# A change to a kernel

A Trainium2 kernel in raw Bass for eight cores. Each change is traced through the code before it is run; then its result is given, and at the end why.

## The inputs

From the reference program:

~~~python
D_MODEL = 1024
BATCH = 8
SEQ = 2048
DEPTH = 2
N_MIXERS = 4
GROUP_WIDTH = D_MODEL // N_MIXERS
D_MIX = N_MIXERS * GROUP_WIDTH
CONV_WIDTH = 31
POOL_WINDOWS = (2, 4, 8, 16)
POOL_GROUP = GROUP_WIDTH // len(POOL_WINDOWS)
SGU_HEADS = 4
SGU_HEAD_DIM = GROUP_WIDTH // SGU_HEADS
SGU_CHUNK = 128
ATT_HEADS = 4
HEAD_DIM = GROUP_WIDTH // ATT_HEADS
KV_DIM = HEAD_DIM
ROPE_DIM = HEAD_DIM // 4
ROPE_THETA = 500000.0
CMP_BLOCK = 32
CMP_STRIDE = 16
SLC_BLOCK = 64
N_SELECT = 8
N_LOCAL = 2
WINDOW = 512
Q_BLOCK = 128
N_BRANCH = 3
D_FF = 4 * D_MODEL
NORM_EPS = 1e-6
NEG_INF = -1e30
FORCE_SCORE = 1e9
IN_WIDTHS = (GROUP_WIDTH, GROUP_WIDTH, GROUP_WIDTH, GROUP_WIDTH, GROUP_WIDTH, ATT_HEADS * HEAD_DIM, KV_DIM, KV_DIM, KV_DIM, KV_DIM, KV_DIM, KV_DIM, ATT_HEADS * N_BRANCH)
D_IN = 5 * GROUP_WIDTH + ATT_HEADS * HEAD_DIM + 6 * KV_DIM + ATT_HEADS * N_BRANCH
def setup_inputs(seed: int = 0) -> dict:
    key = jax.random.key(seed)
    keys = iter(jax.random.split(key, 32))
    f32 = jnp.float32
    L = DEPTH
    def nrm(shape, scale):
        return jax.random.normal(next(keys), shape, f32) * scale
    def gain(shape):
        return 1.0 + nrm(shape, 0.05)
    x = jax.random.normal(next(keys), (BATCH, SEQ, D_MODEL), f32)
    positions = jnp.arange(SEQ, dtype=jnp.int32)[None, :] + jax.random.randint(next(keys), (BATCH, 1), 0, 4096, dtype=jnp.int32)
    return {
        'x': x,
        'positions': positions,
        'pre_mix_norm': gain((L, D_MODEL)),
        'post_mix_norm': gain((L, D_MODEL)),
        'pre_ffn_norm': gain((L, D_MODEL)),
        'post_ffn_norm': gain((L, D_MODEL)),
        'w_in': nrm((L, D_MODEL, D_IN), D_MODEL ** -0.5),
        'conv_w': nrm((L, CONV_WIDTH, GROUP_WIDTH), CONV_WIDTH ** -0.5),
        'conv_b': nrm((L, GROUP_WIDTH), 0.02),
        'conv_ln_g': gain((L, GROUP_WIDTH)),
        'conv_ln_b': nrm((L, GROUP_WIDTH), 0.02),
        'pool_w': nrm((L, len(POOL_WINDOWS), POOL_GROUP, POOL_GROUP), POOL_GROUP ** -0.5),
        'pool_scale': 1.0 + nrm((L, GROUP_WIDTH), 0.1),
        'sgu_ln_g': gain((L, GROUP_WIDTH)),
        'sgu_ln_b': nrm((L, GROUP_WIDTH), 0.02),
        'sgu_w': nrm((L, SGU_HEADS, SGU_CHUNK, SGU_CHUNK), SGU_CHUNK ** -0.5),
        'sgu_b': 1.0 + nrm((L, SGU_HEADS, SGU_CHUNK), 0.05),
        'cmp_k_pe': nrm((L, CMP_BLOCK, KV_DIM), 0.1),
        'cmp_k_w1': nrm((L, CMP_BLOCK * KV_DIM, KV_DIM), (CMP_BLOCK * KV_DIM) ** -0.5),
        'cmp_k_w2': nrm((L, KV_DIM, KV_DIM), KV_DIM ** -0.5),
        'cmp_v_pe': nrm((L, CMP_BLOCK, KV_DIM), 0.1),
        'cmp_v_w1': nrm((L, CMP_BLOCK * KV_DIM, KV_DIM), (CMP_BLOCK * KV_DIM) ** -0.5),
        'cmp_v_w2': nrm((L, KV_DIM, KV_DIM), KV_DIM ** -0.5),
        'w_out': nrm((L, D_MIX, D_MODEL), D_MIX ** -0.5),
        'ffn_w1': nrm((L, D_MODEL, D_FF), D_MODEL ** -0.5),
        'ffn_w2': nrm((L, D_FF, D_MODEL), D_FF ** -0.5),
    }
~~~

## The kernel

This version passes the check below. Parts that the changes do not touch are left out, as marked.

~~~python
import math
import numpy as np
from contextlib import ExitStack
import concourse.bass as bass
import concourse.mybir as mybir
from concourse.bass_utils import run_bass_kernel_spmd
F32 = mybir.dt.float32
BF16 = mybir.dt.bfloat16
I32 = mybir.dt.int32
AF = mybir.ActivationFunctionType
ALU = mybir.AluOpType
AX = mybir.AxisListType
S = 2048
D = 1024
NG = 4
DIN = 1932
DFF = 4096
L = 2
NU = L * NG
NEG = -30000.0
EPS = 1e-6
SCALE = 0.125
TWO_PI = 2.0 * math.pi
class Signal:
    def __init__(self, sem, values, by):
        self.sem = sem
        self.values = values
        self.by = by
        self.count = 0
    def inc(self, *event):
        self.count += self.by
        self.values[event] = self.count
        return self.sem, self.by
    def at(self, *event):
        return self.sem, self.values.get(event, self.by)
    def last(self):
        return self.sem, self.count
class Queue:
    def __init__(self, engine):
        self.engine = engine
        self.seen = {}
    def wait_ge(self, sem, value):
        if self.seen.get(id(sem), 0) < value:
            self.seen[id(sem)] = value
            self.engine.wait_ge(sem, value)
def merged(*threads):
    heads = [[next(t), t] for t in threads]
    while heads:
        head = min(heads, key=lambda h: h[0])
        try:
            head[0] = next(head[1])
        except StopIteration:
            heads.remove(head)
def host_consts():
# ... lines 55 to 77 left out
    c["c_invpool"] = np.concatenate([1.0 / win, (1.0 / cnt).reshape(128, 32)], axis=1).astype(np.float32)
    return c
CONST_SHAPES = {
    "c_ident": [128, 128], "c_ebig": [32, S], "c_overlap": [128, 33], "c_sel": [128, 512],
    "c_invf": [8], "c_invpool": [128, 34],
}
PARAM_SHAPES = {
# ... lines 85 to 90 left out
FEAT_COLS = [256, 0, 384, 128, 1536, 512, 768, 640, 896]
FEATS = [("gate", 0), ("val", 0), ("gate", 1), ("val", 1), ("kvc", 0), ("pool", 0), ("u", 0), ("pool", 1), ("u", 1)]
NF = len(FEATS)
PIECES = [("A", 3), ("A", 3), ("B", 3), ("B", 3), ("feat", 1), ("feat", 3), ("feat", 5), ("feat", 7), ("feat", 8),
          ("hid", 0), ("out", 6), ("out", 6), ("out", 7), ("out", 7)]
NPIECE = len(PIECES)
NWM = 4
NWS = 4
NPT = 6
LAG = 3
N1 = 2
def steps_of(g):
    out = []
    i0 = 4 * g
    for br in (1, 0):
        for hp in range(2):
            for kt in range(0 if br == 0 else max(0, i0 - 4), i0 + 4):
                for h in (2 * hp, 2 * hp + 1):
                    out.append((br, hp, h, kt, max(kt, i0), i0 + 3 if br == 0 else min(kt + 4, i0 + 3)))
    return out
STEPS = [steps_of(g) for g in range(NG)]
FIRST = [sum(len(STEPS[v % NG]) for v in range(u)) for u in range(NU + 1)]
LAST = [{(s[0], s[1]): n for n, s in enumerate(st)} for st in STEPS]
def masked(s):
    br, _, _, kt, qlo, qhi = s
    return qlo == kt, br == 1 and qhi == kt + 4
class Plan:
    def __init__(self, rows):
        t = 0.0
        self.begin, self.end = {}, {}
        for name, cost in rows:
            if name is not None:
                self.begin[name] = t
                self.end[name] = t + cost
            t += cost
        for k in self.begin:
            self.begin[k] /= t
            self.end[k] /= t
def mixer_plan(g):
    ns = len(STEPS[g])
    rows = [(("hT", i), 0.6) for i in range(4)] + [(None, 2.5)]
    rows += [(("A", i), 1.3) for i in range(4)] + [(("B", i), 1.35) for i in range(4)]
    rows += [(("feat", n), 1.75) for n in range(5)] + [(("qk", k), 0.6) for k in range(3)]
    rows += [(("feat", n), 1.75) for n in range(5, 9)] + [(None, 1.0), (("hid", 0), 4.0), (None, 1.5), (("cw2", 0), 0.3), (None, 3.0), (("ckT", 0), 0.1), (None, 1.5)]
    rows += [(("cq", h), 0.3) for h in range(4)] + [(None, 2.0)] + [(("cp", h), 0.4) for h in range(4)] + [(None, 3.0)]
    rows += [(("conv", 0), 7.0), (("conv", 1), 7.0), (None, 1.5), (("stat", 0), 0.5), (("stat", 1), 0.5)]
    rows += [(("pool", 0), 0.3), (("pool", 1), 0.3), (None, 1.5), (("sgu", 0), 1.7), (("sgu", 1), 1.7), (("sel", 0), 0.4), (None, 1.0)]
    rows += [(("s", n), 0.6) for n in range(ns + LAG)]
    rows += [(None, 4.0), (("ot", 0), 0.6), (None, 1.0)]
    rows += [(("out", n), 1.75) for n in range(8)]
    rows += [(None, 5.0)] + [(("hT2", i), 0.6) for i in range(4)] + [(None, 2.0)]
    return Plan(rows)
MIX = [mixer_plan(g) for g in range(NG)]
FFN = Plan([(None, 4.0)] + [(("w1", n), 1.73) for n in range(32)] + [(("w2", n), 0.865) for n in range(64)])
def mt(u, name, k, after=0):
    p = MIX[u % NG]
    return u - 0.12 + (p.end[name, k] + 1e-4 * after if after else p.begin[name, k])
def nt(u, k, after=0):
    return mt(u - 1, "s", k, after) if u else -0.8 + 1e-3 * k + 1e-4 * after
def ft(v, name, k, after=0):
    return v + 1 + (FFN.end[name, k] + 1e-4 * after if after else FFN.begin[name, k])
def build_program(tables):
    nc = bass.Bass("TRN2", target_bir_lowering=False)
    def din(name, shape, dt=F32):
        return nc.dram_tensor(name, list(shape), dt, kind="ExternalInput").ap()
    x_d = din("x", [S, D])
    pos_d = din("positions", [128, 17], I32)
    P = {n: din(n, s) for n, s in PARAM_SHAPES.items()}
    C = {n: din(n, s) for n, s in CONST_SHAPES.items()}
    out_d = nc.dram_tensor("out", [S, D], F32, kind="ExternalOutput").ap()
    x1_d = nc.dram_tensor("x1_d", [L, S, D], F32, kind="Internal").ap()
    x2_d = nc.dram_tensor("x2_d", [S, D], F32, kind="Internal").ap()
    with ExitStack() as st:
        def sb(name, shape, dt=F32):
            return st.enter_context(nc.sbuf_tensor(name, list(shape), dt))
        def signal(name, by=1):
            return Signal(st.enter_context(nc.semaphore(name)), tables.setdefault(name, {}), by)
        def dma_signal(name):
            return signal(name, 16)
        ps = st.enter_context(nc.psum_tensor("ps", [128, 8, 512], F32))
        psb = ps[:].rearrange("p b n -> p (b n)").bitcast(BF16).rearrange("p (b n) -> p b n", b=8)
        xm = sb("xm", [128, 4, D])
        xf = sb("xf", [128, 4, D])
        hT = sb("hT", [128, 8, 512], BF16)
        hT2 = sb("hT2", [128, 8, 512], BF16)
        hn = sb("hn", [128, 4, D], BF16)
        fT = sb("fT", [128, 32, 512], BF16)
        ws = sb("ws", [128, NWS, 2048], BF16)
        wm = sb("wm", [128, NWM, 2048], BF16)
        yb = sb("yb", [128, 4, 512])
        junk = sb("junk", [128, 512], BF16)
        wpk = sb("wpk", [128, 8, 8, 32], BF16)
        RG = sb("RG", [128, 8 * 540], BF16)
        gT = sb("gT", [128, 2, 544], BF16)
        kslc = sb("kslc", [128, S], BF16)
        kwin = sb("kwin", [128, S], BF16)
        vaug = sb("vaug", [128, 16, 2, 65], BF16)
        qx = sb("qx", [128, 4, 512], BF16)
        selB = sb("selB", [128, 16, 32], BF16)
        PT = sb("PT", [128, NPT, 512], BF16)
        oacc = sb("oacc", [128, 4, 256])
        convoT = sb("convoT", [128, 2, 512], BF16)
        mixedT = sb("mixedT", [128, 2, 512], BF16)
        uT = sb("uT", [128, 2, 512], BF16)
        nsaT = sb("nsaT", [128, 2, 512], BF16)
        vtok = sb("vtok", [128, 4, 256], BF16)
        kvcT = sb("kvcT", [128, 528], BF16)
# ... lines 198 to 226 left out
        bns = sb("bns", [128, 4, 8])
        gth = sb("gth", [128, 4, 12])
        gsig = sb("gsig", [128, 4, 12])
        imp = sb("imp", [128, 4, 32])
        top8 = sb("top8", [128, 4, 8])
        selb = sb("selb", [128, 4, 32], BF16)
        cden = sb("cden", [128, 3, 4, 4])
        hden = sb("hden", [128, 2, 2, 4])
        epsb = sb("epsb", [128, 1])
        ctmp = sb("ctmp", [128, 2, 16])
        G = RG[:].rearrange("p (c t) -> p c t", c=8)
        nconv = RG[:, 2048:4096].bitcast(F32).rearrange("p (n t) -> p n t", n=2)
        nsab = RG[:, 0:1024].rearrange("p (i c) -> p i c", i=4)
        tv = oacc
        PTflat = PT[:].rearrange("p n t -> p (n t)")
        rtmp = PTflat[:, 0:1536].bitcast(F32).rearrange("p (i a h d) -> p i a h d", i=4, a=2, h=6)
        qr = PTflat[:, 1536:3072].rearrange("p (i c) -> p i c", i=4)
        chb = PTflat[:, 0:2048].rearrange("p (n t) -> p n t", n=4)
        itmp = tmpA[:, 2, 0:512].rearrange("p (h t j) -> p h t j", h=4, t=4)
        hnf = hT[:].rearrange("p c t -> p (c t)").rearrange("p (i d) -> p i d", i=4)
        otmp = RG[:, 1024:2048].bitcast(F32).rearrange("p (h t d) -> p h t d", h=2, t=4)
        cosT, sinT, nsinT = trig[:, 0], trig[:, 1], trig[:, 2]
        invwin, invcnt = invp[:, 0:2], invp[:, 2:34].rearrange("p (c t) -> p c t", c=2)
        sgub = kwin[64:65, 0:512]
        sgub4 = sgub.rearrange("p (h t) -> p h t", h=4)
        const_in = dma_signal("const_in")
        ident_in = dma_signal("ident_in")
        mask_in = dma_signal("mask_in")
        param_in = dma_signal("param_in")
        wpk_in = dma_signal("wpk_in")
        bc_in = dma_signal("bc_in")
        post_in = [dma_signal(f"post_in{n}") for n in range(2)]
        wm_in = [dma_signal(f"wm_in{n}") for n in range(NWM)]
        ws_in = [dma_signal(f"ws_in{n}") for n in range(NWS)]
        xm_in = [dma_signal(f"xm_in{n}") for n in range(4)]
        xf_in = [dma_signal(f"xf_in{n}") for n in range(4)]
        x1_out = [dma_signal(f"x1_out{n}") for n in range(4)]
        x2_out = [dma_signal(f"x2_out{n}") for n in range(4)]
        gcopy = [dma_signal(f"gcopy{ch}") for ch in range(2)]
        pe_hn = signal("pe_hn")
        pe_tok = signal("pe_tok")
        pe_feat = signal("pe_feat")
        pe_qk = signal("pe_qk")
        pe_cmp = signal("pe_cmp")
        pe_cq = signal("pe_cq")
        pe_cp = signal("pe_cp")
        pe_conv = signal("pe_conv")
        pe_stat = signal("pe_stat")
        pe_pool = signal("pe_pool")
        pe_sgu = signal("pe_sgu")
        pe_sel = signal("pe_sel")
        pe_s = signal("pe_s")
        pe_pv = signal("pe_pv")
        pe_ot = signal("pe_ot")
        pe_out = signal("pe_out")
        pe_w1 = signal("pe_w1")
        pe_w2 = signal("pe_w2")
        act_sin = signal("act_sin")
        act_ss = signal("act_ss")
        act_std = signal("act_std")
        act_hT = signal("act_hT")
        act_tok = signal("act_tok")
        act_feat = signal("act_feat")
        act_q = signal("act_q")
        act_hid = signal("act_hid")
        act_pc = signal("act_pc")
        act_conv = signal("act_conv")
        act_pool = signal("act_pool")
        act_p = signal("act_p")
# ... lines 296 to 298 left out
        act_sy = signal("act_sy")
        dve_const = signal("dve_const")
        dve_ang = signal("dve_ang")
        dve_step = signal("dve_step")
        dve_fstep = signal("dve_fstep")
        dve_hn = signal("dve_hn")
        dve_hT = signal("dve_hT")
        dve_rope = signal("dve_rope")
        dve_bn = signal("dve_bn")
        dve_vtok = signal("dve_vtok")
        dve_gate = signal("dve_gate")
        dve_feat = signal("dve_feat")
        dve_mixed = signal("dve_mixed")
        dve_qk = signal("dve_qk")
        dve_cmp = signal("dve_cmp")
        dve_conv = signal("dve_conv")
        dve_sgu = signal("dve_sgu")
        dve_imp = signal("dve_imp")
        dve_sel = signal("dve_sel")
        dve_o = signal("dve_o")
        dve_oacc = signal("dve_oacc")
        dve_nT = signal("dve_nT")
        dve_x = signal("dve_x")
        dve_f = signal("dve_f")
        dve_x2 = signal("dve_x2")
        pool_sguw = signal("pool_sguw")
        pool_pc = signal("pool_pc")
        pool_ln = signal("pool_ln")
        pool_step = signal("pool_step")
        pool_p = signal("pool_p")
        T, A, V, G_ = nc.tensor, nc.scalar, nc.vector, nc.gpsimd
        def rows(u, i):
            t0 = (4 * (u % NG) + i) * 128
            return slice(t0, t0 + 128)
        def sync_program():
            q = Queue(nc.sync)
            dma = nc.sync.dma_start
            def load_x(u, i, what):
                if what == "n1":
                    if u == 1:
                        q.wait_ge(*dve_hn.at(0, "mix", i))
                    elif u:
                        q.wait_ge(*x1_out[i].at(u - 2))
                elif u < NU - 1:
                    q.wait_ge(*dve_hn.at(u + 1, "mix", i))
                else:
                    q.wait_ge(*x1_out[i].at(u - 1))
                if u >= NG:
                    q.wait_ge(*x2_out[i].at(u - NG))
                src = x_d if u < NG else x2_d
                dma(out=xm[:, i, :], in_=src[rows(u, i), :]).then_inc(*xm_in[i].inc(what, u))
            def mixer():
                yield -1.0
                for i in range(4):
                    load_x(0, i, "n1")
                dma(out=posi[:], in_=pos_d).then_inc(*const_in.inc())
                dma(out=invf[:], in_=C["c_invf"].partition_broadcast(128)).then_inc(*const_in.inc())
                dma(out=cols[:].rearrange("p l c -> p (l c)"), in_=P["p_cols"]).then_inc(*const_in.inc())
                dma(out=invp[:], in_=C["c_invpool"]).then_inc(*const_in.inc("all"))
                dma(out=bc[:].rearrange("p a c -> p (a c)"), in_=P["sgu_ln"][0].partition_broadcast(128)).then_inc(*bc_in.inc(0))
                for w in range(2):
                    dma(out=gpost[:, w, :], in_=P["post"][0, w].partition_broadcast(128)).then_inc(*post_in[w].inc(0))
                for u in range(NU):
                    g = u % NG
                    for ch in range(2):
                        yield mt(u, "feat", 2 * ch + 1, 3)
                        q.wait_ge(*dve_feat.at(u, 2 * ch + 1))
                        if u:
                            q.wait_ge(*pe_conv.at(u - 1, 1))
                            q.wait_ge(*dve_conv.at(u - 1, "out"))
                            q.wait_ge(*pe_ot.at(u - 1))
                        for s in range(4):
                            for b in range(4):
                                dma(out=G[32 * s:32 * s + 32, 4 * ch + b, :], in_=gT[32 * b:32 * b + 32, ch, s:s + 540]).then_inc(*gcopy[ch].inc(u))
                    if u == NG - 1:
                        yield mt(u, "feat", 4)
                        q.wait_ge(*dve_vtok.at(NG - 1, 3))
                        dma(out=bc[:].rearrange("p a c -> p (a c)"), in_=P["sgu_ln"][1].partition_broadcast(128)).then_inc(*bc_in.inc(1))
                    if u < NU - 1:
                        yield mt(u, "cq", 0)
                        for i in range(4):
                            load_x(u + 1, i, "n1")
                    yield mt(u, "s", N1 + 18, 5)
                    for i in range(4):
                        load_x(u, i, "res")
                    for i in range(4):
                        yield mt(u, "out", 2 * i + 1, 6)
                        q.wait_ge(*dve_x.at(u, i))
                        dma(out=x1_d[u // NG, rows(u, i), :], in_=xm[:, i, :]).then_inc(*x1_out[i].inc(u))
                    if u == NG - 1:
                        dma(out=gpost[:, 0, :], in_=P["post"][1, 0].partition_broadcast(128)).then_inc(*post_in[0].inc(1))
            def feed():
                for v in range(NU):
                    for i in range(4):
                        yield ft(v, "w2", 8 + 4 * i)
                        if v:
                            q.wait_ge(*x2_out[i].at(v - 1))
                        q.wait_ge(*x1_out[i].at(v))
                        dma(out=xf[:, i, :], in_=x1_d[v // NG, rows(v, i), :]).then_inc(*xf_in[i].inc(v))
                    for i in range(4):
                        yield ft(v, "w2", 63, 8 + i)
                        q.wait_ge(*dve_x2.at(v, i))
                        dst = x2_d if v < NG else out_d
                        dma(out=dst[rows(v, i), :], in_=xf[:, i, :]).then_inc(*x2_out[i].inc(v))
                    if v == NG - 1:
                        yield ft(v, "w2", 63, 20)
                        dma(out=gpost[:, 1, :], in_=P["post"][1, 1].partition_broadcast(128)).then_inc(*post_in[1].inc(1))
            merged(mixer(), feed())
            for n in range(4):
                q.wait_ge(*x2_out[n].last())
                q.wait_ge(*x1_out[n].last())
        def pool_program():
            q = Queue(nc.gpsimd)
            dma = nc.gpsimd.dma_start
            def load_wm(u, k):
                n = NPIECE * u + k
                l = u // NG
                if n >= NWM:
                    uu, kk = divmod(n - NWM, NPIECE)
                    name, j = PIECES[kk]
                    if name in ("A", "B"):
                        q.wait_ge(*pe_tok.at(uu, name, j))
                    elif name == "feat":
                        q.wait_ge(*pe_feat.at(uu, j))
                    elif name == "hid":
                        q.wait_ge(*pe_cmp.at(uu, "hid"))
                    else:
                        q.wait_ge(*pe_out.at(uu, j))
                slot = wm[:, n % NWM, :]
                if k < 2:
                    t = dma(out=slot[:, 0:1536], in_=P["w_a"][l, k])
                elif k < 4:
                    t = dma(out=slot[:, 0:1584], in_=P["w_b"][l, k - 2])
                elif k < 8:
                    t = dma(out=slot, in_=P["w_feat"][l, k - 4])
                elif k < 9:
                    t = dma(out=slot[:, 0:1024], in_=P["w_feat"][l, 4, :, 0:1024])
                elif k < 10:
                    t = dma(out=slot, in_=P["cmp_w1"][l])
                else:
                    t = dma(out=slot, in_=P["w_out"][l, k - 10])
                t.then_inc(*wm_in[n % NWM].inc(u, k))
            def wm_time(u, k):
                n = NPIECE * u + k
                if n < NWM:
                    return -1.0
                uu, kk = divmod(n - NWM, NPIECE)
                return mt(uu, *PIECES[kk], 1)
            def layer(l):
                dma(out=wpk[:].rearrange("p g a m -> p (g a m)"), in_=P["conv_pk"][l]).then_inc(*wpk_in.inc())
                dma(out=poolw[:].rearrange("p c m -> p (c m)"), in_=P["pool_wd"][l]).then_inc(*wpk_in.inc())
                dma(out=sguwT[:].rearrange("p h t -> p (h t)"), in_=P["sgu_wT"][l]).then_inc(*wpk_in.inc())
                dma(out=sgub, in_=P["sgu_b"][l:l + 1]).then_inc(*wpk_in.inc(l))
                q.wait_ge(*wpk_in.at(l))
                G_.affine_select(out=sguwT[:], in_=sguwT[:], pattern=[[0, 4], [1, 128]], compare_op=ALU.is_ge,
                                 fill=0.0, base=0, channel_multiplier=-1).then_inc(*pool_sguw.inc(l))
            def newton(x, y, t, name, steps=(0, 1, 2)):
                for k in steps:
                    if k:
                        q.wait_ge(*pool_step.last())
                    G_.tensor_tensor(t, y, y, op=ALU.mult).then_inc(*pool_step.inc())
                    q.wait_ge(*pool_step.last())
                    G_.tensor_tensor(t, t, x, op=ALU.mult).then_inc(*pool_step.inc())
                    q.wait_ge(*pool_step.last())
                    G_.tensor_scalar(t, t, -0.5, 1.5, op0=ALU.mult, op1=ALU.add).then_inc(*pool_step.inc())
                    q.wait_ge(*pool_step.last())
                    G_.tensor_tensor(y, y, t, op=ALU.mult).then_inc(*(pool_step.inc() if k < 2 else pool_ln.inc(*name)))
            def mixer():
                yield -1.0
                dma(out=identb[:], in_=C["c_ident"]).then_inc(*ident_in.inc())
                for k in range(NWM):
                    load_wm(0, k)
                q.wait_ge(*dve_bn.at(0, "n1"))
                newton(ssm[:, 0, :], nx[:, 0], nx[:, 1], (0, "n1"))
                q.wait_ge(*dve_const.at("zeros"))
                dma(out=kslc[64:96, :], in_=C["c_ebig"]).then_inc(*mask_in.inc())
                dma(out=vcmp[:, 64:97], in_=C["c_overlap"]).then_inc(*mask_in.inc())
                dma(out=selB[:].rearrange("p i j -> p (i j)"), in_=C["c_sel"]).then_inc(*mask_in.inc("all"))
                dma(out=peT[:].rearrange("p l k -> p (l k)"), in_=P["cmp_pe"].rearrange("p l k -> p (l k)")).then_inc(*param_in.inc())
                dma(out=w2kv[:], in_=P["cmp_w2"]).then_inc(*param_in.inc("all"))
                layer(0)
                for u in range(NU):
                    g = u % NG
                    pieces = list(range(NWM if u == 0 else 0, NPIECE))
                    todo = [("load", k, wm_time(u, k)) for k in pieces]
                    todo += [("pc", h, mt(u, "cq", h, 3)) for h in range(4)]
                    todo += [("p", n, mt(u, "s", n, 3)) for n, s in enumerate(STEPS[g]) if any(masked(s))]
                    todo += [("v", 0, mt(u, "B", 3, 4))] + [("conv", k, mt(u, "s", 3 + 4 * k, 4)) for k in range(3)]
                    if u < NU - 1:
                        todo.append(("n1", 0, nt(u + 1, N1 + 9, 2)))
                    if u == NG:
                        todo.append(("wpk", 0, mt(u - 1, "sgu", 1, 1)))
                    for what, k, t in sorted(todo, key=lambda e: e[2]):
                        yield t
                        if what == "load":
                            load_wm(u, k)
                        elif what == "wpk":
                            q.wait_ge(*pe_conv.at(u - 1, 1))
                            q.wait_ge(*pe_sgu.at(u - 1, 1))
                            layer(1)
                        elif what == "v":
                            q.wait_ge(*dve_bn.at(u, "v"))
                            newton(bns[:, :, 7], nv[:, 0], nv[:, 1], (u, "v"))
                        elif what == "conv":
                            q.wait_ge(*dve_conv.at(u, "seed"))
                            newton(tmpA[:, 3, 0:512], nconv[:, 0], nconv[:, 1], (u, "conv"), (k,))
                        elif what == "n1":
                            q.wait_ge(*dve_bn.at(u + 1, "n1"))
                            newton(ssm[:, 0, :], nx[:, 0], nx[:, 1], (u + 1, "n1"))
                        elif what == "pc":
                            pt = PT[0:32 * g + 32, k, :]
                            q.wait_ge(*act_pc.at(u, k))
                            G_.affine_select(out=pt, in_=pt, pattern=[[1, 512]], compare_op=ALU.is_ge, fill=0.0,
                                             base=g * 512 - 15, channel_multiplier=-16).then_inc(*pool_pc.inc(u, k))
                        else:
                            N = FIRST[u] + k
                            _, _, _, kt, qlo, qhi = STEPS[g][k]
                            diag, edge = masked(STEPS[g][k])
                            q.wait_ge(*act_p.at(N))
                            t = None
                            if diag:
                                pt = PT[:, N % NPT, 0:128]
                                t = G_.affine_select(out=pt, in_=pt, pattern=[[1, 128]], compare_op=ALU.is_ge, fill=0.0, base=0, channel_multiplier=-1)
                            if edge:
                                pt = PT[:, N % NPT, (qhi - qlo) * 128:(qhi - qlo + 1) * 128]
                                t = G_.affine_select(out=pt, in_=pt, pattern=[[-1, 128]], compare_op=ALU.is_ge, fill=0.0, base=-1, channel_multiplier=1)
                            t.then_inc(*pool_p.inc(N))
            def feed():
                for v in range(NU):
                    for k in range(32):
                        n = 32 * v + k
                        if n < NWS:
                            yield -0.5
                        else:
                            vv, kk = divmod(n - NWS, 32)
                            if kk < 16:
                                yield ft(vv, "w1", 2 * kk + 1, 1)
                                q.wait_ge(*pe_w1.at(vv, 2 * kk + 1))
                            else:
                                yield ft(vv, "w2", 4 * (kk - 16) + 3, 1)
                                q.wait_ge(*pe_w2.at(vv, 4 * (kk - 16) + 3))
                        src = P["ffn_w1"][v // NG, k] if k < 16 else P["ffn_w2"][v // NG, k - 16]
                        dma(out=ws[:, n % NWS, :], in_=src).then_inc(*ws_in[n % NWS].inc(v, k))
            merged(mixer(), feed())
        def pe_program():
            q = Queue(nc.tensor)
            def wait_wm(u, k):
                q.wait_ge(*wm_in[(NPIECE * u + k) % NWM].at(u, k))
            def piece(u, k):
                return wm[:, (NPIECE * u + k) % NWM, :]
            def mixer():
                for u in range(NU):
                    l, g = divmod(u, NG)
                    for i in range(4):
                        yield mt(u, "hT", i)
                        if u == 0:
                            q.wait_ge(*ident_in.at())
                        else:
                            q.wait_ge(*dve_hT.at(u - 1, "ffn"))
                            q.wait_ge(*act_hT.at(u - 1, "ffn"))
                        q.wait_ge(*dve_hn.at(u, "mix", i))
                        for c in range(8):
                            t = T.transpose(psb[:, c // 2, (c % 2) * 512 + i * 128:(c % 2) * 512 + (i + 1) * 128],
                                            hn[:, i, c * 128:(c + 1) * 128], identb[:])
                        t.then_inc(*pe_hn.inc(u, "mix", i))
                    for n, (name, wid) in enumerate((("A", 384), ("B", 396))):
                        for i in range(4):
                            yield mt(u, name, i)
                            if n == 0:
                                q.wait_ge(*dve_hT.at(u, "mix"))
                                q.wait_ge(*act_hT.at(u, "mix"))
                            else:
                                q.wait_ge(*dve_rope.at(u, i))
                            for c in range(8):
                                if c % 4 == 0:
# ... lines 574 to 635 left out
                    for a in range(2):
                        t = T.matmul(ps[r0:r0 + 32, 3, 64 * a:64 * a + 64], lhsT=hid[:, a, :], rhs=w2kv[:, l, a, :], start=True, stop=True)
                    t.then_inc(*pe_cmp.inc(u, "w2"))
                    yield mt(u, "ckT", 0)
                    q.wait_ge(*act_feat.at(u, 8))
# ... lines 641 to 696 left out
                    def scores(n):
                        br, _, h, kt, qlo, qhi = steps[n]
                        N = FIRST[u] + n
# ... lines 700 to 710 left out
                    def values(n):
                        br, hp, h, kt, qlo, qhi = steps[n]
                        N = FIRST[u] + n
# ... lines 714 to 742 left out
                    for n in range(8):
                        yield mt(u, "out", n)
                        i, dh = divmod(n, 2)
                        bank = 2 * (i % 2) + dh
                        q.wait_ge(*dve_nT.at(u))
                        q.wait_ge(*dve_conv.at(u, "out"))
                        if i >= 2:
                            q.wait_ge(*dve_x.at(u, i - 2))
                        wait_wm(u, 10 + 2 * dh)
                        wait_wm(u, 11 + 2 * dh)
                        for c in range(8):
                            src, cc = mix[c]
                            w = piece(u, 10 + 2 * dh + c // 4)[:, (c % 4) * 512:(c % 4 + 1) * 512]
                            t = T.matmul(ps[:, bank, :], lhsT=src[:, cc, i * 128:(i + 1) * 128], rhs=w, start=(c == 0), stop=(c == 7))
                        t.then_inc(*pe_out.inc(u, n))
                    for i in range(4):
                        yield mt(u, "hT2", i)
                        q.wait_ge(*dve_x.at(u, 3))
                        q.wait_ge(*dve_hn.at(u, "ffn", i))
                        for c in range(8):
                            t = T.transpose(psb[:, c // 2, (c % 2) * 512 + i * 128:(c % 2) * 512 + (i + 1) * 128],
                                            hnf[:, i, c * 128:(c + 1) * 128], identb[:])
                        t.then_inc(*pe_hn.inc(u, "ffn", i))
            def feed():
                for v in range(NU):
                    for n in range(32):
                        yield ft(v, "w1", n)
                        q.wait_ge(*dve_hT.at(v, "ffn"))
                        q.wait_ge(*act_hT.at(v, "ffn"))
                        if n >= 4:
                            q.wait_ge(*act_relu.at(v, n - 4))
                        elif v:
                            q.wait_ge(*dve_x2.at(v - 1, n))
                        slot = (32 * v + n // 2) % NWS
                        q.wait_ge(*ws_in[slot].at(v, n // 2))
                        for c in range(8):
                            w = ws[:, slot, c * 256 + (n % 2) * 128:c * 256 + (n % 2 + 1) * 128]
                            t = T.matmul(ps[:, 4 + n % 4, :], lhsT=w, rhs=hT2[:, c, :], start=(c == 0), stop=(c == 7))
                        t.then_inc(*pe_w1.inc(v, n))
                    for n in range(64):
                        yield ft(v, "w2", n)
                        j, ti = divmod(n, 4)
                        dh, s8 = divmod(j, 8)
                        slot = (32 * v + 16 + j) % NWS
                        q.wait_ge(*ws_in[slot].at(v, 16 + j))
                        q.wait_ge(*dve_f.at(v, 4 * s8 + 3))
                        if s8 == 0:
                            if dh:
                                q.wait_ge(*act_y.at(v, 0, ti))
                            else:
                                q.wait_ge(*act_relu.at(v, 28 + ti))
                        for c in range(4):
                            t = T.matmul(ps[:, 4 + ti, :], lhsT=fT[:, s8 * 4 + c, ti * 128:(ti + 1) * 128], rhs=ws[:, slot, c * 512:(c + 1) * 512],
                                         start=(s8 == 0 and c == 0), stop=(s8 == 7 and c == 3))
                        t.then_inc(*pe_w2.inc(v, n))
            merged(mixer(), feed())
        def act_program():
            q = Queue(nc.scalar)
            def std(u, which, i):
                w = ("mix", "y", "ffn").index(which)
                q.wait_ge(*act_ss.at(u, which, i))
                A.activation(out=stm[:, w, i:i + 1], in_=ssm[:, w, i:i + 1], func=AF.Sqrt, bias=epsb[:, 0:1]).then_inc(*act_std.inc(u, which, i))
            def squares(u, i):
                if u:
                    q.wait_ge(*pe_hn.at(u - 1, "mix", i))
                    q.wait_ge(*pool_ln.at(u - 1, "n1"))
                q.wait_ge(*xm_in[i].at("n1", u))
                A.activation(out=hn[:, i, :], in_=xm[:, i, :], func=AF.Square, scale=1.0 / 32, accum_out=ssm[:, 0, i:i + 1]).then_inc(*act_ss.inc(u, "mix", i))
            def mixer():
                yield -0.9
                for i in range(4):
                    squares(0, i)
                q.wait_ge(*dve_const.at("zeros"))
                q.wait_ge(*dve_ang.at("ang"))
                A.activation(out=trig[:, 0:2].rearrange("p a i j -> p (a i j)"), in_=tmpA[:, 0, 0:272], func=AF.Sin).then_inc(*act_sin.inc())
                for u in range(NU):
                    l, g = divmod(u, NG)
                    yield mt(u, "hT", 3, 1)
                    q.wait_ge(*const_in.at("all"))
# ... lines 822 to 896 left out
                    for n, (br, hp, h, kt, qlo, qhi) in enumerate(STEPS[g]):
                        N = FIRST[u] + n
                        ncol = (qhi - qlo + 1) * 128
                        if u < NU - 1 and N1 <= n < N1 + 8 and n % 2 == 0:
                            yield nt(u + 1, n, 1)
                            squares(u + 1, (n - N1) // 2)
# ... lines 903 to 931 left out
                    if u:
                        q.wait_ge(*pe_w1.at(u - 1, 31))
                    for c in (2, 3, 6, 7):
                        t = A.activation(out=hT2[:, c, :], in_=psb[:, c // 2, (c % 2) * 512:(c % 2 + 1) * 512], func=AF.Identity, scale=cols[:, l, 8 + c:9 + c])
                    t.then_inc(*act_hT.inc(u, "ffn"))
            def ffn_squares(u, i):
                q.wait_ge(*dve_x.at(u, i))
                q.wait_ge(*act_ss.at(u, "y", i))
                A.activation(out=hnf[:, i, :], in_=xm[:, i, :], func=AF.Square, scale=1.0 / 32, accum_out=ssm[:, 2, i:i + 1]).then_inc(*act_ss.inc(u, "ffn", i))
                std(u, "ffn", i)
            def feed():
                for v in range(NU):
                    for n in range(32):
                        yield ft(v, "w1", n, 1)
                        q.wait_ge(*pe_w1.at(v, n))
                        if n >= 4:
                            q.wait_ge(*dve_f.at(v, n - 4))
                        elif v:
                            q.wait_ge(*dve_x2.at(v - 1, n))
                        A.activation(out=yb[:, n % 4, :], in_=ps[:, 4 + n % 4, :], func=AF.Relu).then_inc(*act_relu.inc(v, n))
                    for dh in range(2):
                        for ti in range(4):
                            n = 32 * dh + 28 + ti
                            yield ft(v, "w2", n, 1)
                            q.wait_ge(*pe_w2.at(v, n))
                            if dh == 0:
                                q.wait_ge(*dve_f.at(v, 28 + ti))
                                A.copy(yb[:, ti, :], ps[:, 4 + ti, :])
                            q.wait_ge(*act_y.last())
                            A.activation(out=junk[:], in_=ps[:, 4 + ti, :], func=AF.Square, scale=1.0 / 32, accum_out=ssf[:, ti, dh:dh + 1]).then_inc(*act_y.inc(v, dh, ti))
                            if dh:
                                q.wait_ge(*act_y.at(v, 1, ti))
                                A.activation(out=stf[:, ti:ti + 1], in_=ssf[:, ti, 0:1], func=AF.Identity, bias=ssf[:, ti, 1:2]).then_inc(*act_sy.inc(v, ti, 0))
                                q.wait_ge(*act_sy.at(v, ti, 0))
                                A.activation(out=stf[:, ti:ti + 1], in_=stf[:, ti:ti + 1], func=AF.Sqrt, bias=epsb[:, 0:1]).then_inc(*act_sy.inc(v, ti, 1))
            merged(mixer(), feed())
        def dve_program():
            q = Queue(nc.vector)
            def step(t):
                return t.then_inc(*dve_step.inc())
            def after():
                q.wait_ge(*dve_step.last())
# ... lines 974 to 1015 left out
            def rotate(x, o, r, cs, sn, ns):
                step(V.tensor_tensor(r[0], x, cs, op=ALU.mult))
                V.tensor_tensor(r[1][..., 0, :], x[..., 1, :], ns, op=ALU.mult)
                return step(V.tensor_tensor(r[1][..., 1, :], x[..., 0, :], sn, op=ALU.mult))
            def norm(u, which, i):
                w = ("mix", "y", "ffn").index(which)
                q.wait_ge(*act_std.at(u, which, i))
                step(V.reciprocal(rsm[:, w, i:i + 1], stm[:, w, i:i + 1]))
                after()
            def guess(x, y):
                step(V.tensor_scalar(y.bitcast(I32), x.bitcast(I32), 1, None, op0=ALU.logical_shift_right))
                after()
                return V.tensor_scalar(y.bitcast(I32), y.bitcast(I32), -1.0, float(0x5F3759DF), op0=ALU.mult, op1=ALU.add)
            def n1_guess(u):
                for i in range(4):
                    q.wait_ge(*act_ss.at(u, "mix", i))
                if u:
                    q.wait_ge(*dve_hn.at(u - 1, "mix", 3))
                step(V.tensor_scalar(ssm[:, 0, :], ssm[:, 0, :], EPS, None, op0=ALU.add))
                after()
                guess(ssm[:, 0, :], nx[:, 0]).then_inc(*dve_bn.inc(u, "n1"))
            def n1_scale(u, i):
                q.wait_ge(*pool_ln.at(u, "n1"))
                V.tensor_scalar(hn[:, i, :], xm[:, i, :], nx[:, 0, i:i + 1], None, op0=ALU.mult).then_inc(*dve_hn.inc(u, "mix", i))
            def early(u, n):
                if u < NU - 1:
                    if n == N1 + 9:
                        yield nt(u + 1, n, 1)
                        n1_guess(u + 1)
                    elif N1 + 14 <= n < N1 + 18:
                        yield nt(u + 1, n, 1)
                        n1_scale(u + 1, n - N1 - 14)
            def mixer():
                yield -1.0
                start()
                n1_guess(0)
                for i in range(4):
                    n1_scale(0, i)
                for u in range(NU):
                    l, g = divmod(u, NG)
                    last_pv = FIRST[u] - 1
                    yield mt(u, "hT", 0)
# ... lines 1058 to 1188 left out
                    yield mt(u, "cw2", 0, 1)
                    q.wait_ge(*pe_cmp.at(u, "w2"))
                    q.wait_ge(*mask_in.at("all"))
                    if u:
# ... lines 1193 to 1260 left out
                    def conv_scale():
                        q.wait_ge(*pool_ln.at(u, "conv"))
                        q.wait_ge(*dve_conv.at(u, "seed"))
                        step(V.tensor_tensor(hf, hf, nconv[:, 0].unsqueeze(1).to_broadcast([128, 2, 512]), op=ALU.mult))
                        after()
                        for ch in range(2):
                            t = V.tensor_scalar(tmpA[:, ch, 0:512], tmpA[:, ch, 0:512], lnh[:, l, ch:ch + 1], lnh[:, l, 2 + ch:3 + ch], op0=ALU.mult, op1=ALU.add)
                        t.then_inc(*dve_conv.inc(u, "z"))
                    def conv_silu():
                        q.wait_ge(*act_conv.at(u, "t"))
                        q.wait_ge(*dve_conv.at(u, "z"))
                        if u:
                            q.wait_ge(*pe_out.at(u - 1, 7))
                        V.scalar_tensor_tensor(convoT[:], tmpA[:, 2:4, 0:512], 1.0, tmpA[:, 0:2, 0:512], op0=ALU.add, op1=ALU.mult).then_inc(*dve_conv.inc(u, "out"))
# ... lines 1275 to 1303 left out
                    def residual(i):
                        norm(u, "y", i)
                        q.wait_ge(*post_in[0].at(l))
                        q.wait_ge(*xm_in[i].at("res", u))
                        y = ps[:, 2 * (i % 2):2 * (i % 2) + 2, :]
                        step(V.scalar_tensor_tensor(y, y, rsm[:, 1, i:i + 1], gpost[:, 0, :].rearrange("p (a d) -> p a d", a=2), op0=ALU.mult, op1=ALU.mult))
                        after()
                        x = xm[:, i, :].rearrange("p (a d) -> p a d", a=2)
                        V.tensor_tensor(x, y, x, op=ALU.add).then_inc(*dve_x.inc(u, i))
                    def ffn_norm(i):
                        norm(u, "ffn", i)
                        V.tensor_scalar(hnf[:, i, :], xm[:, i, :], rsm[:, 2, i:i + 1], None, op0=ALU.mult).then_inc(*dve_hn.inc(u, "ffn", i))
# ... lines 1316 to 1325 left out
                    if u:
                        q.wait_ge(*pe_w1.at(u - 1, 31))
                    for c in (0, 1, 4, 5):
                        t = V.tensor_scalar(hT2[:, c, :], psb[:, c // 2, (c % 2) * 512:(c % 2 + 1) * 512], cols[:, l, 8 + c:9 + c], None, op0=ALU.mult)
                    t.then_inc(*dve_hT.inc(u, "ffn"))
            def feed():
                def fstep(t):
                    return t.then_inc(*dve_fstep.inc())
                def fafter():
                    q.wait_ge(*dve_fstep.last())
                for v in range(NU):
                    for n in range(32):
                        yield ft(v, "w1", n, 2)
                        q.wait_ge(*act_relu.at(v, n))
                        if v:
                            q.wait_ge(*pe_w2.at(v - 1, 63))
                        V.tensor_tensor(fT[:, n, :], yb[:, n % 4, :], yb[:, n % 4, :], op=ALU.mult).then_inc(*dve_f.inc(v, n))
                    for ti in range(4):
                        yield ft(v, "w2", 60 + ti, 3)
                        q.wait_ge(*act_sy.at(v, ti, 1))
                        fstep(V.reciprocal(rsf[:, ti:ti + 1], stf[:, ti:ti + 1]))
                        fafter()
                        q.wait_ge(*post_in[1].at(v // NG))
                        q.wait_ge(*xf_in[ti].at(v))
                        V.scalar_tensor_tensor(ps[:, 4 + ti, :], ps[:, 4 + ti, :], rsf[:, ti:ti + 1], gpost[:, 1, 512:1024], op0=ALU.mult, op1=ALU.mult)
                        fstep(V.scalar_tensor_tensor(yb[:, ti, :], yb[:, ti, :], rsf[:, ti:ti + 1], gpost[:, 1, 0:512], op0=ALU.mult, op1=ALU.mult))
                        fafter()
                        V.tensor_tensor(xf[:, ti, 512:1024], ps[:, 4 + ti, :], xf[:, ti, 512:1024], op=ALU.add)
                        V.tensor_tensor(xf[:, ti, 0:512], yb[:, ti, :], xf[:, ti, 0:512], op=ALU.add).then_inc(*dve_x2.inc(v, ti))
            merged(mixer(), feed())
        sync_program()
        pool_program()
        pe_program()
        act_program()
        dve_program()
    return nc
def laid_out(inputs):
    w = {n: np.asarray(v, dtype=np.float32) for n, v in inputs.items()}
    o = {}
    def by_partition(v, n):
        return v.reshape(L, n, 128).transpose(0, 2, 1)
    o["p_cols"] = np.concatenate([by_partition(w["pre_mix_norm"], 8), by_partition(w["pre_ffn_norm"], 8), by_partition(w["conv_b"], 2),
                                by_partition(w["conv_ln_g"], 2), by_partition(w["conv_ln_b"], 2), by_partition(w["pool_scale"], 2)],
# ... lines 1369 to 1396 left out
    o["ffn_w2"] = w["ffn_w2"].reshape(L, 8, 4, 128, 2, 512).transpose(0, 4, 1, 3, 2, 5).reshape(L, 16, 128, 2048)
    return {n: np.ascontiguousarray(o[n].reshape(PARAM_SHAPES[n])) for n in PARAM_SHAPES}
def make_in_maps(inputs, consts):
    maps = []
    shared = laid_out(inputs)
    for b in range(8):
        pos = np.asarray(inputs["positions"][b], dtype=np.int32)
        pos = np.concatenate([pos.reshape(16, 128).T, pos[15::16].reshape(128, 1)], axis=1)
        m = {"x": np.ascontiguousarray(inputs["x"][b], dtype=np.float32), "positions": np.ascontiguousarray(pos)}
        m.update(shared)
        m.update(consts)
        maps.append(m)
    return maps
_CACHE = {}
def kernel(**inputs):
    inputs = {n: np.asarray(v) for n, v in inputs.items()}
    if "nc" not in _CACHE:
        tables = {}
        build_program(tables)
        _CACHE["nc"] = build_program(tables)
    nc = _CACHE["nc"]
    maps = make_in_maps(inputs, host_consts())
    res = run_bass_kernel_spmd(nc, maps, core_ids=list(range(8)))
    return np.stack([np.asarray(r["out"]) for r in res.results], axis=0).astype(np.float32)
~~~

## The check

Each version is built for the chip and then run in the instruction-level simulator with its race detector on. The run must end, and the outputs must be finite and agree with the reference within bounds. A version can fail by a data race, a semaphore race, a deadlock, NaN or inf, wrong values, a read of memory that it has not written, or a refusal by the build. The simulator fills memory that was never written with NaN and refuses most reads of bytes that still belong to an earlier tile.

## Change 1, to the kernel above

~~~diff
--- before.py
+++ after.py
@@ -160,6 +160,7 @@
     out_d = nc.dram_tensor("out", [S, D], F32, kind="ExternalOutput").ap()
     x1_d = nc.dram_tensor("x1_d", [L, S, D], F32, kind="Internal").ap()
     x2_d = nc.dram_tensor("x2_d", [S, D], F32, kind="Internal").ap()
+    wb_d = nc.dram_tensor("wb_d", [L, 32, 128, 2048], BF16, kind="Internal").ap()
     with ExitStack() as st:
         def sb(name, shape, dt=F32):
             return st.enter_context(nc.sbuf_tensor(name, list(shape), dt))
@@ -258,6 +259,7 @@
         post_in = [dma_signal(f"post_in{n}") for n in range(2)]
         wm_in = [dma_signal(f"wm_in{n}") for n in range(NWM)]
         ws_in = [dma_signal(f"ws_in{n}") for n in range(NWS)]
+        wb_out = [dma_signal(f"wb_out{n}") for n in range(NWS)]
         xm_in = [dma_signal(f"xm_in{n}") for n in range(4)]
         xf_in = [dma_signal(f"xf_in{n}") for n in range(4)]
         x1_out = [dma_signal(f"x1_out{n}") for n in range(4)]
@@ -330,6 +332,15 @@
         def rows(u, i):
             t0 = (4 * (u % NG) + i) * 128
             return slice(t0, t0 + 128)
+        def slot_time(v, k):
+            return ft(v, "w1", 2 * k + 1, 1) if k < 16 else ft(v, "w2", 4 * (k - 16) + 3, 1)
+        def wait_slot(q, v, k):
+            if k < 16:
+                q.wait_ge(*pe_w1.at(v, 2 * k + 1))
+            else:
+                q.wait_ge(*pe_w2.at(v, 4 * (k - 16) + 3))
+            if v % NG == 0:
+                q.wait_ge(*wb_out[(32 * v + k) % NWS].at(v, k))
         def sync_program():
             q = Queue(nc.sync)
             dma = nc.sync.dma_start
@@ -403,7 +414,22 @@
                     if v == NG - 1:
                         yield ft(v, "w2", 63, 20)
                         dma(out=gpost[:, 1, :], in_=P["post"][1, 1].partition_broadcast(128)).then_inc(*post_in[1].inc(1))
-            merged(mixer(), feed())
+            def weights():
+                for v in range(NU):
+                    for k in range(32):
+                        n = 32 * v + k
+                        slot = n % NWS
+                        if v % NG == 0:
+                            yield ft(v, "w1", 2 * k) if k < 16 else ft(v, "w2", 4 * (k - 16))
+                            q.wait_ge(*ws_in[slot].at(v, k))
+                            dma(out=wb_d[v // NG, k], in_=ws[:, slot, :]).then_inc(*wb_out[slot].inc(v, k))
+                        else:
+                            vv, kk = divmod(n - NWS, 32)
+                            yield slot_time(vv, kk)
+                            wait_slot(q, vv, kk)
+                            q.wait_ge(*wb_out[slot].at(v - v % NG, k))
+                            dma(out=ws[:, slot, :], in_=wb_d[v // NG, k]).then_inc(*ws_in[slot].inc(v, k))
+            merged(mixer(), feed(), weights())
             for n in range(4):
                 q.wait_ge(*x2_out[n].last())
                 q.wait_ge(*x1_out[n].last())
@@ -524,19 +550,15 @@
                                 t = G_.affine_select(out=pt, in_=pt, pattern=[[-1, 128]], compare_op=ALU.is_ge, fill=0.0, base=-1, channel_multiplier=1)
                             t.then_inc(*pool_p.inc(N))
             def feed():
-                for v in range(NU):
+                for v in range(0, NU, NG):
                     for k in range(32):
                         n = 32 * v + k
                         if n < NWS:
                             yield -0.5
                         else:
                             vv, kk = divmod(n - NWS, 32)
-                            if kk < 16:
-                                yield ft(vv, "w1", 2 * kk + 1, 1)
-                                q.wait_ge(*pe_w1.at(vv, 2 * kk + 1))
-                            else:
-                                yield ft(vv, "w2", 4 * (kk - 16) + 3, 1)
-                                q.wait_ge(*pe_w2.at(vv, 4 * (kk - 16) + 3))
+                            yield slot_time(vv, kk)
+                            wait_slot(q, vv, kk)
                         src = P["ffn_w1"][v // NG, k] if k < 16 else P["ffn_w2"][v // NG, k - 16]
                         dma(out=ws[:, n % NWS, :], in_=src).then_inc(*ws_in[n % NWS].inc(v, k))
             merged(mixer(), feed())
~~~

### Trace

1. The diff in order.
 - New DRAM tensor `wb_d`, `[L, 32, 128, 2048]` BF16, Internal.
 - New semaphores `wb_out[0..3]`, DMA signals with step 16.
 - New helpers `slot_time(v, k)` and `wait_slot(q, v, k)`; the second waits on `pe_w1` or `pe_w2`, and on `wb_out` when `v % NG == 0`.
 - New sync thread `weights()`: for v = 0 and 4 it stores `ws[:, slot, :]` into `wb_d`; for the other v it loads `ws` from `wb_d` and increments `ws_in[slot]`.
 - `merged(mixer(), feed(), weights())` on the sync queue.
 - Pool `feed()` now runs only v = 0 and 4, still incrementing `ws_in`, with the old waits replaced by `wait_slot`.

2. New DRAM tensor. Each `wb_d[l, k]` is [128, 2048] BF16, the same shape and type as `ws[:, slot, :]`. The sync queue generates its descriptors in hardware, and the Trainium skill's DMA page ties a dtype cast to the GpSimd queue. Both new DMAs are BF16 to BF16, so no cast is asked for; the casting load from `P["ffn_w1"]` (F32 by `din`'s default) stays on `nc.gpsimd`. Legal operands on both sides.

3. Who writes `wb_d` before its read? The load for v = 1, k = 0 waits on `wb_out[slot].at(v - v % NG, k)`, which is `at(0, 0)`, and the store for (0, 0) increments exactly that event. For v = 5 it is `at(4, k)`, with `wb_d[1, k]` written by v = 4. The pairing of names is sound.

4. Values of `wb_out`. Slot is n % 4, and 32v is a multiple of 4, so slot is k % 4. All increments come from `weights()`: v = 0 gives slot 0 the values 16 (k=0), 32 (k=4), up to 128 (k=28); v = 4 gives 144 up to 256. One thread makes them in order, so these numbers agree with the run.

5. Is a slot overwritten while its store to `wb_d` still reads it? The next write to the slot of (0, 0) is the Pool load at n = 4, with `divmod(0, 32)` = (0, 0). `wait_slot` waits on `pe_w1.at(0, 1)` and then, since 0 % 4 == 0, on `wb_out[0].at(0, 0)`. At the change of hands, sync's v = 1, k = 0 has n = 32 and (vv, kk) = (0, 28): it waits on `pe_w2.at(0, 51)` and `wb_out[0].at(0, 28)`. Pool's v = 4, k = 0 has n = 128 and (3, 28): it waits on `pe_w2.at(3, 51)`, and 3 % 4 is not 0, so no store is outstanding. The wait lines by name protect the slot.

6. Values of `ws_in`, which now has two issuing programs. Does its numbering follow the run? `Signal.inc` does `self.count += self.by` and `self.values[event] = self.count`. The count advances in the order Python reaches the calls, not in the order the chip executes them. The bottom of the build calls `sync_program()` first and `pool_program()` second. Before the change only Pool called `ws_in[...].inc`, so the two orders agreed.

7. The numbers for slot 0. `sync_program()` traces `weights()` to its end, with `inc(v, k)` for v = 1, 2, 3, 5, 6, 7, eight k values each.
 - (1, 0) gets 16, (1, 4) gets 32, (1, 28) gets 128.
 - (2, 0) gets 144; (3, 28) gets 384; (5, 0) gets 400.
 - (7, 28) gets 6 × 8 × 16 = 768.
 - Only then does `pool_program()` run: (0, 0) gets 784, (0, 4) gets 800, (0, 28) gets 896; (4, 0) gets 912 and (4, 28) gets 1024.
 The total of 1024 is 64 increments of 16, so the sum is right and the assignment is permuted.

8. Does the second build mend this? `kernel` calls `build_program(tables)` twice; `signal` passes `tables.setdefault(name, {})`, so the second build's `at` returns the first build's recorded values. In the first build an unknown event falls back to `self.by`, 16, but that program is discarded. `self.count` starts at 0 again in the second build and records the same numbers. The program that runs therefore holds 784 for `ws_in[0].at(0, 0)`. The table carries the wrong number rather than correcting it.

9. Running the first trips. Pool loads (0, 0) to (0, 3) at time -0.5, one to each slot, and each `ws_in[n]` rises to 16. Pool's next load, (0, 4), needs `pe_w1.at(0, 1)`. TensorE at v = 0, n = 0 reaches `q.wait_ge(*ws_in[slot].at(v, n // 2))`, i.e. `ws_in[0] >= 784`. The semaphore holds 16. The first `pe_w1` increment sits behind this wait.

10. Can anything else raise `ws_in[0]` to 784? That takes 49 increments.
 - Pool's second one waits for `pe_w1.at(0, 1)`, behind the TensorE wait.
 - Sync's first store waits on `ws_in[0].at(0, 0)`, also 784, so the sync queue stops there as well.
 - Sync's load for (1, 0) is later in that same queue, and moreover needs `pe_w2.at(0, 51)` and `wb_out[0].at(0, 28)`.
 No increment is reachable. TensorE, sync and Pool all wait on a value that only work behind those waits can produce. The sync and TensorE waits are circular on every schedule.

11. Does `Queue.wait_ge` skip the bad wait? It skips only when `seen` is already at least the value; the first wait on `ws_in[0]` in either queue finds 0 < 784 and is issued. It does not hide the stall.

12. Later consequences, had it gone on: TensorE's wait for (1, 0) would ask for 16, below the 896 already seen, and would be dropped, leaving the reload unordered with the matmul. That is a race in the program text, but it lies behind a wait that never clears, so execution does not get there.

13. Remaining place: the thread order on sync. The store for (0, 0) is at time `ft(0, "w1", 0)`, somewhat above 1, so unit 0's mixer work largely precedes it; the first FFN is reached before the stop. Left-out parts of `mixer` do not touch `ws_in`'s numbering, because `sync_program()` and `pool_program()` are printed whole, with the two threads above, and both are traced before the programs that have left-out lines.

14. Weighing. The slot and `wb_d` protection is sound by event name, but the recorded values for `ws_in` are permuted because a single `Signal` is counted across two programs traced one after the other. The stall at `ws_in[0] >= 784` is certain and met first, ahead of the dropped-wait race of step 12. The forecast is a deadlock at the first FFN matmul and the first sync store.

Verdict before the run: it deadlocks (chance of passing: 2 in 100).

### Result

The version deadlocked.

~~~text
DeadlockException: Deadlock detected!
simulate(): machine quiescent with 5 timeline(s) still parked — deadlock:
  Core 0: PE waits for PL, PL waits for PE.
  Core 0: PE is stuck at I-3870 (EventSemaphore, just before kernel.py:802): ws_in0 (Sem112) is 16 and must be >= 784. PL I-1435 (DMACopy, kernel.py:563) would add 16, but comes 2 instructions after I-1433, where PL is stuck; 62 more instructions would add to it.
  Core 0: PL is stuck at I-1433 (EventSemaphore, just before kernel.py:563): pe_w1 (Sem154) is 0 and must be >= 2. PE I-3878 (Matmult, kernel.py:802) would add 1, but comes 8 instructions after I-3870, where PE is stuck; 255 more instructions would add to it.
  Core 0: SP is stuck at I-132 (EventSemaphore, just before kernel.py:425): ws_in0 (Sem112) is 16 and must be >= 784. PL I-1435 (DMACopy, kernel.py:563) would add 16, but comes 2 instructions after I-1433, where PL is stuck; 62 more instructions would add to it. What other engines have yet to add would bring it only to 256, and what SP would add comes after this wait.
  Core 0: ACT is stuck at I-15425 (EventSemaphore, just before kernel.py:874): pe_feat (Sem140) is 13 and must be >= 14. PE I-3888 (Matmult, kernel.py:616) would add 1, but comes 18 instructions after I-3870, where PE is stuck; 58 more instructions would add to it.
  Core 0: DVE is stuck at I-19239 (EventSemaphore, just before kernel.py:1364): act_relu (Sem169) is 0 and must be >= 1. ACT I-15429 (Activation, kernel.py:973) would add 1, but comes 4 instructions after I-15425, where ACT is stuck; 255 more instructions would add to it.
~~~

## Trying a fix

Steps 6 to 10 found it: `ws_in0` at 16 against 784 parks PE and SP, and PL's `pe_w1` 0 against 2 follows. A repair must number each issuer's loads in run order; separate `wb_in` semaphores for reloads do so, and also remove step 12's dropped waits.

~~~diff
--- before.py
+++ after.py
@@ -261,4 +261,5 @@
         ws_in = [dma_signal(f"ws_in{n}") for n in range(NWS)]
         wb_out = [dma_signal(f"wb_out{n}") for n in range(NWS)]
+        wb_in = [dma_signal(f"wb_in{n}") for n in range(NWS)]
         xm_in = [dma_signal(f"xm_in{n}") for n in range(4)]
         xf_in = [dma_signal(f"xf_in{n}") for n in range(4)]
@@ -429,5 +430,5 @@
                             wait_slot(q, vv, kk)
                             q.wait_ge(*wb_out[slot].at(v - v % NG, k))
-                            dma(out=ws[:, slot, :], in_=wb_d[v // NG, k]).then_inc(*ws_in[slot].inc(v, k))
+                            dma(out=ws[:, slot, :], in_=wb_d[v // NG, k]).then_inc(*wb_in[slot].inc(v, k))
             merged(mixer(), feed(), weights())
             for n in range(4):
@@ -797,5 +798,5 @@
                             q.wait_ge(*dve_x2.at(v - 1, n))
                         slot = (32 * v + n // 2) % NWS
-                        q.wait_ge(*ws_in[slot].at(v, n // 2))
+                        q.wait_ge(*(wb_in if v % NG else ws_in)[slot].at(v, n // 2))
                         for c in range(8):
                             w = ws[:, slot, c * 256 + (n % 2) * 128:c * 256 + (n % 2 + 1) * 128]
@@ -807,5 +808,5 @@
                         dh, s8 = divmod(j, 8)
                         slot = (32 * v + 16 + j) % NWS
-                        q.wait_ge(*ws_in[slot].at(v, 16 + j))
+                        q.wait_ge(*(wb_in if v % NG else ws_in)[slot].at(v, 16 + j))
                         q.wait_ge(*dve_f.at(v, 4 * s8 + 3))
                         if s8 == 0:
~~~

Pool alone numbers `ws_in` (16 to 128, then 144 to 256) and sync alone numbers `wb_in` (16 to 768), so every TensorE wait asks for its own load. Each later increment on a slot follows the waits of its readers through `pe_w1`, `pe_w2` or `wb_out`. Four more semaphores should fit. The remaining risk is a stall from the thread order on sync; the printed times place each store and reload after the events it needs. Chance of passing: 91 in 100.

The patched version passed the check.

The pass confirms that counts kept apart per issuing queue let the run end, with no race found and outputs within bounds; the patched version was not run on a chip. The patch cures the fault: each TensorE wait now asks for the load it uses. It adds no wait of its own and keeps the `wb_d` store and reload, at the price of four semaphores. No further printed place needs mending.

## Why change 1 failed

The deciding rule is the code's: `Signal.inc` numbers an event when Python traces the call, so a count is right only if tracing order is running order. Before the change `ws_in` was incremented by Pool alone, in one queue, and the two orders agreed. A chip would hang too: the Trainium skill's hang page lists unsatisfiable semaphore waits as a cause (not run).

The trace in hindsight. The forecast was right. Step 7's table of values decided it, with steps 9 and 10 confirming that nothing reaches 784; the message adds a limit of 256 for the sync queue's wait that the trace did not count. The dropped wait of step 12 lies behind the stall and was not run. The patched version lacks it, because `wb_in` has its own entry in `seen` and its values rise in the order of TensorE's waits. Step 13 rests partly on left-out `mixer` lines. The deadlock left open whether the `wb_d` ordering holds; the patched version kept those lines and passed.

To carry over. When a second engine's program begins to increment a semaphore whose wait values are numbered in tracing order, compare the order in which the programs are traced with the order in which their increments happen on the run.
